# A change to a kernel

A Trainium2 kernel in raw Bass. Each change is traced through the code before it is run; then its result is given, and at the end why.

## The inputs

From the reference program:

~~~python
D_MODEL = 2048
BATCH = 1
SEQ = 256
DEPTH = 1
N_MEM = 256
EPS = 1e-6
CONV_WIDTH = D_MODEL
CONV_K = 31
GLA_HEADS = 4
GLA_DK = D_MODEL // 2
GLA_DV = D_MODEL
GLA_DKH = GLA_DK // GLA_HEADS
GLA_DVH = GLA_DV // GLA_HEADS
GLA_RANK = 16
GLA_TAU = 16.0
CHUNK = 64
MEM_HEADS = 4
MEM_HD = 128
MEM_WIDTH = MEM_HEADS * MEM_HD
N_BRANCH = 3
SPLIT_SIZES = [
    CONV_WIDTH,
    CONV_WIDTH,
    CONV_WIDTH,
    GLA_DK,
    GLA_DK,
    GLA_DV,
    GLA_DV,
    GLA_RANK,
    MEM_WIDTH,
    MEM_WIDTH,
    N_BRANCH * D_MODEL,
]
SPLITS = [int(s) for s in np.cumsum(SPLIT_SIZES)[:-1]]
D_IN = int(sum(SPLIT_SIZES))
_first_inputs = first_inputs
_narrow_inputs = first_inputs
N_HEADS = 16
HEAD_DIM = 128
N_KV_HEADS = 4
KV_REP = N_HEADS // N_KV_HEADS
D_ATTN = N_HEADS * HEAD_DIM
D_KV = N_KV_HEADS * HEAD_DIM
IDX_HEADS = 8
IDX_DIM = 64
TOPK_MAX = 256
Q_BLOCK = 128
SGU_CHUNK = 128
SGU_GROUPS = 16
D_SGU = D_MODEL
SGU_GROUP_DIM = D_SGU // SGU_GROUPS
D_FF = 4 * D_MODEL
def setup_inputs(seed=0):
    out = dict(first_inputs(seed))
    for name, value in second_inputs(seed + 1).items():
        if name != "x":
            out[name + "_2"] = value
    for name, value in third_inputs(seed + 2).items():
        if name != "x":
            out[name + "_3"] = value
    return out
def setup_inputs(seed=0):
    import zlib
    import numpy as np
    out = dict(_drawn_inputs(seed))
    spreads = {}
    factors = {}
    for name, (base, spread) in spreads.items():
        noise = np.random.default_rng([zlib.crc32(name.encode()), seed]).standard_normal(out[name].shape)
        drawn = base * np.exp(spread * noise) if base else spread * noise
        out[name] = __import__('jax').numpy.asarray(drawn.astype(out[name].dtype))
    for name, factor in factors.items():
        out[name] = (out[name] * factor).astype(out[name].dtype)
    return out
~~~

## The kernel

This version passes the check below. Parts that the changes do not touch are left out, as marked.

~~~python
from contextlib import ExitStack
import numpy as np
import concourse.bass as bass
from concourse import mybir
F32 = mybir.dt.float32
F32R = mybir.dt.float32r
ACT = mybir.ActivationFunctionType
ALU = mybir.AluOpType
AX = mybir.AxisListType
P = 128
T = 256
TT = T // P
D = 2048
DC = D // P
# ... lines 15 to 67 left out
def build(nc, ins, out, blocks):
    plan = stream_plan(blocks)
    units = [(name, u, kc, cols) for name, n, kc, cols in plan for u in range(n)]
    with ExitStack() as ctx:
# ... lines 72 to 75 left out
        def twin(name, shape):
            at = -(-nc.sbuf_base // 32) * 32
# ... lines 78 to 85 left out
        Y, Tm = arena[2:4]
# ... lines 87 to 90 left out
        ident = sb("ident", [P, P])
        stat = sb("stat", [P, 4, T])
        small = sb("small", [P, 64])
        psg = ctx.enter_context(nc.psum_tensor("ps_gemm", [P, 4, 512], F32))
        psa = ctx.enter_context(nc.psum_tensor("ps_aux", [P, 4, 512], F32))
        def vec(name, c):
            return vecs[:, bass.ds(c + VEC_AT[name], 1)]
        def pair(hi, lo, a=0, b=DC):
# ... lines 99 to 172 left out
        def prefetch(sp, g0, n):
            g, end = g0 + 2, min(g0 + n + 2, len(units))
# ... lines 175 to 207 left out
        def unit_work(eng, quarter, g0, i2, j, epilogue, split, late, lagged):
            more = g0 + j + 1 + (i2 if type(i2) is int else 0) < len(units)
            at, g = (0, g0 + j + i2) if type(i2) is int else (i2, g0 + j)
# ... lines 211 to 241 left out
        def pe_body(pe, g0, rhs, natural, fresh=None, wide=False):
# ... lines 243 to 245 left out
            def body(i2, j, quarters=range(4)):
# ... lines 247 to 249 left out
                for q in quarters:
                    ring_slot, part, _, n = quarter_of(g0 + j, q)
                    whi, wlo = w_hi[q % 2], ring_lo[ring_slot][:, part]
                    def sweep(passes, first, last):
                        for c in range(TT if natural else cols // cw):
                            bank = psg[:, 2 * slot + c, :]
# ... lines 256 to 267 left out
                    def wide_sweep(first):
                        for c in range(2):
                            bank = psg[:, 2 * slot + c, :]
# ... lines 271 to 289 left out
        class Prod:
# ... lines 291 to 358 left out
            def views(s, i2, j):
                slot = (s.g0 + j) % 2
                ps = tmp2[slot][:, :, :] if s.wide else psg[0:s.rows, 2 * slot:2 * slot + 2, 0:T]
# ... lines 362 to 391 left out
            def half_out(s, act, i2, j):
# ... lines 393 to 395 left out
                nc.scalar.activation(tmp[slot][:, :, :], second, ACT.Copy, scale=s.scale if s.kind == "copy" else 1.0).then_inc(half_copied, 1)
# ... lines 397 to 450 left out
            def act_epilogue(s, act, i2, j):
                if s.kind in DVE_ONLY and not s.wide:
                    return
                slot, ps, d = s.views(i2, j)
# ... lines 455 to 463 left out
                if s.kind in ("copy", "copy_groups"):
                    nc.scalar.activation(d, ps, ACT.Copy, scale=s.scale).then_inc(bank_free, 1)
# ... lines 466 to 493 left out
            def dve(s, dve):
                if s.feeds and len(s.feeds[2]) == 2:
                    g, h = (vecs[:, VEC_AT[x]:VEC_AT[x] + DC] for x in s.feeds[2])
                    nc.vector.tensor_tensor(small[:, 0:DC], g, h, ALU.mult).then_inc(gains_in, 1)
                    dve.wait_ge(gains_in, st.gains.index(s.feeds[2]) + 1)
# ... lines 499 to 512 left out
            def dve_finish(s, dve, i2, j):
                slot, ps, d = s.views(i2, j)
# ... lines 515 to 518 left out
                if s.kind == "scaled":
                    if not s.wide:
                        dve.wait_ge(quarters_done, 4 * i2 + (4 * (s.g0 + j) + 4))
                    nc.vector.scalar_tensor_tensor(out=d, in0=ps, scalar=s.scale, in1=by_token(2), op0=ALU.mult, op1=ALU.mult).then_inc(bank_free, 1)
                    return
                if s.kind == "resid":
                    if not s.wide:
                        dve.wait_ge(quarters_done, 4 * i2 + (4 * (s.g0 + j) + 4))
                    nc.vector.tensor_tensor(d, ps, d, ALU.add).then_inc(bank_free, 1)
# ... lines 528 to 537 left out
                if s.kind == "mul_add":
                    if not s.wide:
                        dve.wait_ge(quarters_done, 4 * i2 + (4 * (s.g0 + j) + 4))
                    nc.vector.tensor_tensor(tmp2[slot][:, :, :], ps, s.src[:, bass.ds(2 * i2 + (2 * j + s.at), 2), :], ALU.mult).then_inc(dve_mid, 1)
# ... lines 542 to 568 left out
        class Run:
            def __init__(s, *args, dve_body=None, loads=(), pre=None, dve_pre=None, loads_after=None, loads_at=1, sp_first=None, ahead=None):
# ... lines 571 to 574 left out
                if loads:
                    (s.loaded,) = stage_sems("loaded")
            def sp(s, sp):
# ... lines 578 to 584 left out
                for src, dst in s.loads:
                    sp.dma_start(dst, ins[src] if type(src) is str else src).then_inc(s.loaded, 16)
# ... lines 587 to 656 left out
        def stage_sems(*names):
            nstage[0] += 1
            return [sem(f"s{nstage[0]}_{n}") for n in names]
        def linker(eng, chain):
            count = [0]
            def link(x):
                count[0] += 1
                x.then_inc(chain, 1)
                eng.wait_ge(chain, count[0])
# ... lines 666 to 670 left out
        sq_ready, sums_done, root_in, root_done, chain, normed = [
            sem("norm_" + n) for n in ("sq_ready", "sums_done", "root_in", "root_done", "dve_chain", "normed")]
# ... lines 673 to 675 left out
        def rms(dve, link, sums, roots, n, ps=None, out=None):
            ps, out = (psa[:, 0, 0:T], stat[:, 3, :]) if ps is None else (ps, out)
            dve.wait_ge(sums_done, sums)
            nc.vector.tensor_scalar(out, ps, 1.0 / (n * P), EPS, ALU.mult, ALU.add).then_inc(root_in, 1)
# ... lines 680 to 685 left out
        def make_split(src, dst, n, gain, split, pick=lambda c: stat[:, 3, :]):
# ... lines 687 to 696 left out
        def chain_linker(dve):
            def link(x):
                linked[0] += 1
                x.then_inc(chain, 1)
                dve.wait_ge(chain, linked[0])
            return link
        def layer_norm_silu(buf, gain, bias, scratch, side, gate, gated, taps_done, then, decays):
# ... lines 704 to 708 left out
            two = lambda ap: ap.rearrange("p (a t) -> p a t", a=1).broadcast_to([P, 2, T])
# ... lines 710 to 812 left out
        def first_product(lead, then, gain, src, split, sums, factors, opening=None, mid=None, loads=(), dve_body=None):
# ... lines 814 to 824 left out
            if mid:
                spill, buf, gain1 = mid
                (spilled,) = stage_sems("spilled")
# ... lines 828 to 922 left out
        class Opening:
            def __init__(s, x, squares, split, gain):
                s.x, s.squares, s.split, s.gain = x, squares, split, gain
                s.x_in = stage_sems(*[f"x_in{q}" for q in range(4)])
                s.vecs_in, s.consts = stage_sems("vecs_in", "consts_in")
# ... lines 928 to 930 left out
            def sp(s, sp):
# ... lines 932 to 937 left out
                sp.dma_start(ident[:, :], ins["ident"]).then_inc(s.consts, 16)
# ... lines 939 to 967 left out
        def last_norm(src, gain, dst, add=None, add_in=None):
# ... lines 969 to 993 left out
        def attention(nh, qk, v, o, pbuf, ptbuf, mask=None, causal=False, side=(), gate=None, split=None, quarters=None, act_first=None, dve_between=None, loads=None, table=None):
            (qk_done, mx_done, exp_done, p_done, chain, tr_done, trc_done, o_done, oc_done) = stage_sems(
# ... lines 996 to 1000 left out
            if gate:
                (gate_sig,) = stage_sems("gate_sig")
# ... lines 1003 to 1007 left out
            blocks = [(s, t) for s in range(TT) for t in range(TT) if not causal or s <= t]
            pflat, ptflat = [[x[:, b, :, :].rearrange("p t s -> p (t s)") for b in range(2)] for x in (pbuf, ptbuf)]
            with stage() as block:
# ... lines 1011 to 1051 left out
                def _(dve):
                    count = [0]
                    def link(x):
                        count[0] += 1
                        x.then_inc(chain, 1)
                        dve.wait_ge(chain, count[0])
                    def maximum(h):
                        dve.wait_ge(qk_done, h + 1)
                        ps = psa[:, h % 2, :].rearrange("p (t s) -> p t s", t=TT)
                        src = ps
# ... lines 1062 to 1070 left out
                        nc.vector.tensor_reduce(small[:, 4 * (h % 2):4 * (h % 2) + 2], src, AX.X, ALU.max, negate=True).then_inc(mx_done, 1)
# ... lines 1072 to 1109 left out
                def _(act):
                    def exps(h):
# ... lines 1112 to 1114 left out
                        for t in range(TT):
                            src = psa[:, h % 2, keys[t]] if mask is None else pflat[h % 2][:, keys[t]]
# ... lines 1117 to 1128 left out
                    for h in range(nh):
# ... lines 1130 to 1138 left out
                        nc.scalar.activation(ptflat[h % 2][:, 0:len(blocks) * P], psa[:, 2, 0:len(blocks) * P], ACT.Copy).then_inc(trc_done, 1)
# ... lines 1140 to 1146 left out
        S = arena
        H = pair(1, 0)
        state = {"x": ins["x_t"]}
        def enter(gain, then, **kw):
# ... lines 1151 to 1156 left out
            src, gain1, feeds, sums = state["left"]
# ... lines 1158 to 1161 left out
        def block_1(own):
# ... lines 1163 to 1166 left out
            U, CV = S[3], S[5]
            (conv_step,) = stage_sems("conv_step")
# ... lines 1169 to 1211 left out
            summed = stage_sems("z_done", "z_abs", "z_log", "decays_in")
# ... lines 1213 to 1217 left out
            M, MH, MQ, MV = S[4], pair(7, 4), S[6], S[5]
# ... lines 1219 to 1230 left out
            X = S[5]
# ... lines 1232 to 1277 left out
        def gla_output(O, CV, M, o_used, top_done):
# ... lines 1279 to 1283 left out
            mem_in, folds = stage_sems("mem_in", "squares_folded")
# ... lines 1285 to 1287 left out
            with stage() as block:
                @block.sync
                def _(sp):
                    gla_z.sp(sp)
                    sp.wait_ge(o_used, 16)
                    sp.dma_start(M[:, :, :], ins["mem_t"]).then_inc(mem_in, 16)
                    gla_out.sp(sp)
                @block.scalar
                def _(act):
# ... lines 1297 to 1312 left out
                    for u in range(gla_out.n):
                        for part in range(4):
                            gla_out.act_part(act, u, part)
                            if u == 1:
                                act.wait_ge(mem_in, 16)
                                nc.scalar.activation(mem_squares[:, 4 * part:4 * part + 4, :], M[:, 4 * part:4 * part + 4, :], ACT.Square).then_inc(sq_ready, 1)
# ... lines 1319 to 1408 left out
        def gated_linear_attention(QK, Vn, masks, stt, tables, decays_in):
# ... lines 1410 to 1412 left out
            diff_ready, exp_ready, links, top_done, ops_ready, levels_done, scores_ready, o_done, o_used = stage_sems(
# ... lines 1414 to 1419 left out
            with stage() as block:
# ... lines 1421 to 1424 left out
                def _(dve):
# ... lines 1426 to 1448 left out
                    def scores(h, t):
                        dve.wait_ge(levels_done, 2 * h + t + 1)
                        ps = psa[:, 2 * t:2 * t + 2, :].rearrange("p b (l t) -> p (b l) t", l=4)
                        link(v.tensor_tensor(sc[t], ps, masks[:, :, :], ALU.mult))
                        v.tensor_reduce(stt[:, t, t * P:(t + 1) * P], sc[t].rearrange("p l t -> p t l"), AX.X, ALU.add).then_inc(scores_ready, 1)
# ... lines 1454 to 1531 left out
                def _(pe):
# ... lines 1533 to 1536 left out
                    for h in range(GLA_HEADS):
# ... lines 1538 to 1562 left out
                        for c in range(4):
                            if c > 1:
                                pe.wait_ge(o_used, 4 * h + c - 1)
                            col, bank = (4 * h + c) * P, psa[:, 1 + 2 * (c % 2), :]
                            nc.tensor.matmul(bank[:, 0:T], Vn[:, 0, col:col + P], stt[:, 0, :], start=True, stop=False)
                            nc.tensor.matmul(bank[:, P:T], Vn[:, 1, col:col + P], stt[:, 1, P:T], start=False, stop=True).then_inc(o_done, 1)
# ... lines 1569 to 1575 left out
        CH = 64
        NCH = T // CH
        def rwkv(own):
            sb = own.sb
            RK, VD, LW, AA = S[2], S[3], S[4], S[5]
            spill_g = nc.dram_tensor("gate_rwkv_spill", (P, DC, T), F32, kind="Internal").ap()
            blk = sb("head_ones", [P, P])
            masks64 = sb("chunk_masks", [P, 2, 2, CH])
# ... lines 1584 to 1592 left out
            steps, tanh_in, tanh_out, low_done, low_used, kk_in, kk_squared, kk_sums, kk_root = stage_sems(
                "dve_steps", "tanh_in", "tanh_out", "lowrank_done", "lowrank_used", "kk_ready", "kk_squared", "kk_sums", "kk_root")
            (stored,) = stage_sems("gate_stored")
# ... lines 1596 to 1720 left out
        def rwkv_scan(own, scan, RK, VD, LW, AA, scan_masks, stored, tables):
            sb = own.sb
            early, late = [[S[7], 0], [S[8], 0]], [[S[6], 0]]
            def carve(slots, n):
                for slot in slots:
                    if slot[1] + n <= DC * T:
                        slot[1] += n
                        return slot[0][:, :, :].rearrange("p c t -> p (c t)")[:, slot[1] - n:slot[1]]
                raise AssertionError("arena is full")
            masks64, m16_ts, m16_st, reset = scan_masks
            def by(ap):
                return ap.rearrange("p (c n) -> p c n", c=NCH)
            def two(ap):
                return ap.rearrange("p (k c n) -> p k c n", k=2, c=NCH)
            def per_chunk(mask):
                return mask.rearrange("p (a n) -> p a n", a=1).broadcast_to([P, NCH, mask.shape[-1]])
            class Dir:
                pass
            dirs = []
            for d in range(2):
# ... lines 1741 to 1747 stand in the diff
                q.tok = carve(early, 256 * (4 - d)).rearrange("p (k c n) -> p k c n", k=4 - d, c=NCH)
                q.EX = carve(early, 1024).rearrange("p (k n) -> p k n", k=4) if d else stat
                q.SQ0 = two(carve(early, 512))
                q.S = by(carve(early, 256))
                q.RT = by(carve(early, 256))
                q.M1 = carve(late, 512).rearrange("p (c k n) -> p c k n", c=NCH, k=2)
                q.M2 = carve(late, 512).rearrange("p (c k n) -> p c k n", c=NCH, k=2)
                q.SQ1 = two(carve(late, 512))
                q.B = [by(carve(late, 256)) for _ in range(2)]
                q.GC = [sb(f"gc{d}{k}", [P, NCH]) for k in range(2)]
                q.TT, q.Z0 = q.SQ1[:, 1], q.RT
                q.W1T, q.U = q.SQ0[:, 0], q.SQ0[:, 1]
                q.ka, q.kf = tmp[d][:, 0, :], tmp[d][:, 1, :]
# ... lines 1761 to 1767 stand in the diff
            act_step = stage_sems("act_step0", "act_step1")
            dve_step = stage_sems("dve_step0", "dve_step1")
            (bonus,) = stage_sems("bonus")
            scan.y_done, scan.y_copied, scan.bonus = y_done, y_copied, bonus
            beside = [Prod("z_mla", H, "copy"), Prod("mla_qkv_a", H, "copy")]
            unit0 = beside[0].g0
            assert beside[0].n + beside[1].n == NC8
            assert unit0 % 2 == 0
            out_banks = (psg[:, 1, 0:T], psa[:, 3, 0:T])
            def product(pe, u, q, piece):
                g = unit0 + u
                slot, part, _, n = quarter_of(g, q)
                whi, wlo = w_hi[q % 2], ring_lo[slot][:, part]
                if piece == 2:
                    pe.wait_ge(lo_ready, n + 1)
                    for c in range(2):
# ... lines 1784 to 1799 left out
            def product_out(act, u):
                act.wait_ge(quarters_done, 4 * (unit0 + u) + 4)
                nc.scalar.activation(LW[:, NC8 + u, :], out_banks[0], ACT.Copy)
                nc.scalar.activation(VD[:, NC8 + u, :], out_banks[1], ACT.Copy).then_inc(bank_free, 1)
            PIECES = {("gram", 1): ((0, 0), (0, 1)), ("d2", 0): ((0, 2), (1, 0)), ("d8", 1): ((1, 1),), ("b8", 1): ((1, 2),), ("n1", 1): ((2, 0),),
                      ("n2", 1): ((2, 1),), ("cz", 1): ((2, 2),), ("tt", 0): ((3, 0),), ("tt", 1): ((3, 1),), ("w", 1): ((3, 2),)}
            STEPS = [("tok", 1, 1), ("gram", 0, 1), ("d2", 1, 0), ("d4", 1, 1), ("d8", 1, 1), ("b8", 0, 1), ("t16", 1, 0),
                     ("n1", 1, 0), ("n2", 1, 0), ("cz", 1, 1), ("tt", 0, 1), ("w", 1, 0)]
            for k in range(NCH):
                if k:
                    STEPS.append((("u", k), 0, 1))
                if k < NCH - 1:
                    STEPS.append((("s", k), 0, 1))
            NS = len(STEPS)
            NA = sum(x[1] for x in STEPS)
            ND = sum(x[2] for x in STEPS)
            def seen(n, col):
                return sum(x[col] for x in STEPS[:n])
# ... lines 1818 to 1825 stand in the diff
                    for c in range(NCH):
                        for R in HALVES:
                            x = mm(out[R, c * CH:(c + 1) * CH], lhs[R, c, :], rhs[R, c, :], start=True, stop=True)
                    return x
# ... lines 1830 to 1848 stand in the diff
                elif name == "d4":
                    each(X0, E2T, E2)
                    each(X1, E2, E2T)
                    x = each(q.Z, E2, q.B[0])
                elif name == "d8":
                    each(X0, DT, Dm)
                    x = each(q.Z, Dm, q.B[1])
                elif name == "b8":
                    x = each(q.Z, E2, q.B[0])
                elif name == "t16":
                    for c in range(NCH):
                        for R in HALVES:
                            x = mm(X0[R, c * CH:(c + 1) * CH], q.B[1][R, c, :], ident[R, R], start=True, stop=True)
                elif name == "n1":
                    each(X0, q.RT, E2T)
                    x = each(X1, E2T, q.RT)
                elif name == "n2":
                    x = each(X0, DT, Dm)
                elif name == "cz":
                    each(q.Z, E2, q.B[1])
                    x = each(q.Y, q.M2[:, :, 0, :], VT)
# ... lines 1870 to 1904 stand in the diff
                    return cp(q.SQ1[:, 0], by(q.X[:, 0:T]))
                if name == "t16":
                    return cp(q.SQ1[:, 1], by(q.X[:, 0:T]))
# ... lines 1908 to 1914 stand in the diff
                x.then_inc(chain, 1)
                dve.wait_ge(chain, links[0])
            def dve_emit(dve, it, d, q, name):
                tt = nc.vector.tensor_tensor
                Z = by(q.Z[:, 0:T])
                if name == "tok":
                    return tt(q.SQ0[:, 0], Z, per_chunk(m16_ts[:, d, :]), ALU.mult)
# ... lines 1922 to 1930 stand in the diff
                    for R in HALVES:
                        x = tt(q.B[0][R], q.SQ0[R, 1], ident[R, R].rearrange("p (a n) -> p a n", a=1).broadcast_to([CH, NCH, CH]), ALU.add)
                    return x
                if name == "d4":
                    return tt(q.B[1], Z, q.B[0], ALU.add)
                if name == "d8":
                    return tt(q.B[0], Z, q.B[1], ALU.add)
                if name == "b8":
                    return tt(q.B[1], Z, q.B[0], ALU.add)
                if name == "cz":
                    return tt(q.B[0], Z, q.B[1], ALU.add)
                if name == "tt":
                    return tt(q.TT, Z, q.B[0], ALU.add)
                c = q.order[name[1]]
                if name[0] == "u":
                    return tt(q.U[:, c, :], q.Y[:, 0:CH], q.U[:, c, :], ALU.add)
                return nc.vector.scalar_tensor_tensor(out=q.S[:, name[1] + 1, :], in0=q.S[:, name[1], :], scalar=q.GC[it % 2][:, c:c + 1],
                                                      in1=q.Z[:, 0:CH], op0=ALU.mult, op1=ALU.add)
            def exponents(dve, it, d):
                v, q = nc.vector, dirs[d]
                lw = channels(LW, 8 * d + it)
# ... lines 1952 to 1960 left out
                v.tensor_copy(q.GC[it % 2][:, :], by(q.ka)[:, :, CH - 1]).then_inc(prep_in[d], 1)
            def exponentials(act, it, d):
                q = dirs[d]
                act.wait_ge(prep_in[d], it + 1)
                nc.scalar.activation(q.EX[:, 3, :], q.EX[:, 0, :], ACT.Exp, scale=RATE).then_inc(prep_exp, 1)
                act.wait_ge(prep_exp, it * 6 + 3 * d + 1)
                nc.scalar.activation(q.EX[:, 0:3, :], q.EX[:, 0:3, :], ACT.Exp, scale=-RATE).then_inc(prep_exp, 1)
                nc.scalar.activation(q.GC[it % 2][:, :], q.GC[it % 2][:, :], ACT.Exp, scale=-RATE).then_inc(prep_exp, 1)
# ... lines 1969 to 1975 left out
            def operands(dve, it, d):
                v, q = nc.vector, dirs[d]
                AR = q.AR[it % 2]
                dve.wait_ge(prep_exp, it * 6 + 3 * d + 3)
# ... lines 1980 to 1984 left out
                v.tensor_tensor(q.bkp[:, 1, :], q.kf, q.EX[:, 2, :], ALU.mult).then_inc(prepared[d], 1)
            def key_bonus(dve, it, end):
# ... lines 1987 to 1993 left out
                v.scalar_tensor_tensor(out=x, in0=x, scalar=2.0, in1=channels(RK, 8 + it), op0=ALU.add, op1=ALU.mult).then_inc(bonus, 1)
                dve.wait_ge(bonus, 3 * it + 2)
                v.scalar_tensor_tensor(out=x, in0=x, scalar=vcol("rwkv_r_k_3", it), in1=channels(RK, it), op0=ALU.mult, op1=ALU.mult).then_inc(bonus, 1)
# ... lines 1997 to 2009 left out
            def first_exps(act):
                for d in range(2):
                    exponentials(act, 0, d)
            scan.first, scan.first_exps = first, first_exps
            with stage() as block:
# ... lines 2015 to 2017 left out
                        p.sp(sp)
                @block.tensor
                def _(pe):
                    pe.wait_ge(started, 1)
                    for quarter, piece in PIECES["gram", 1]:
                        product(pe, 0, quarter, piece)
                    pe.wait_ge(bank_free, unit0 + 2)
                    for it in range(NC8):
                        for n, (name, _, _) in enumerate(STEPS):
                            for d, q in enumerate(dirs):
                                if n == 0:
                                    pe.wait_ge(prepared[d], it + 1)
                                    if it and d == 1:
                                        pe.wait_ge(y_copied, it)
                                if it or seen(n, 1):
                                    pe.wait_ge(act_step[d], it * NA + seen(n, 1))
# ... lines 2034 to 2048 stand in the diff
                        for n, (name, a, _) in enumerate(STEPS):
                            if a:
                                for d, q in enumerate(dirs):
                                    act.wait_ge(pe_step[d], it * NS + n + 1)
                                    act_emit(q, d, name).then_inc(act_step[d], 1)
                            if name == "d2":
                                round_weights(act, 0, unit0 + it, 2)
                            if name == "n1":
                                round_weights(act, 0, unit0 + it, 3)
                            if name == "t16" and it + 1 < NC8:
                                exponentials(act, it + 1, 0)
                            if name == "n2" and it + 1 < NC8:
                                exponentials(act, it + 1, 1)
                        product_out(act, it)
                        for q in range(2):
                            round_weights(act, 0, unit0 + it + 1, q)
                        act.wait_ge(y_done, it + 1)
                        nc.scalar.activation(channels(LW, it), dirs[1].X[:, 0:T], ACT.Copy).then_inc(y_copied, 1)
                @block.vector
                def _(dve):
                    for it in range(NC8):
                        ahead = it + 1 < NC8
                        for n, (name, _, a) in enumerate(STEPS):
                            if a:
                                for d, q in enumerate(dirs):
                                    dve.wait_ge(pe_step[d], it * NS + n + 1)
# ... lines 2075 to 2093 left out
        def rwkv_out(own, scan, blk, RK, VD, LW, AA, spill_g):
# ... lines 2095 to 2097 left out
            (normal, affine, steps) = stage_sems("normal", "affine", "dve_steps")
# ... lines 2099 to 2105 left out
            squared, rooted, p1, p2 = stage_sems("squared", "rooted", "pe_done", "pe_used")
            qk_sq, qk_sums, qk_in, qk_root, qk_raw = stage_sems("qk_squares", "qk_sums", "qk_means", "qk_roots", "qk_raw")
# ... lines 2108 to 2110 left out
            (gate_back,) = stage_sems("gate_back")
            with stage() as block:
                @block.sync
                def _(sp):
                    sp.wait_ge(scan.y_done, NC8)
# ... lines 2116 to 2120 left out
                def _(dve):
# ... lines 2122 to 2134 left out
                    for q in range(4):
                        side.dve_part(dve, 0, q)
                        for c in (2 * q, 2 * q + 1):
                            dve.wait_ge(p1, 2 * c + 2)
                            v.scalar_tensor_tensor(out=G6[:, c, :], in0=psa[:, 2 * (c % 2), 0:T], scalar=-1.0 / 64, in1=YR[:, c, :], op0=ALU.mult, op1=ALU.add)
                            v.tensor_tensor(G7[:, c, :], psa[:, 2 * (c % 2) + 1, 0:T], VD[:, c, :], ALU.mult).then_inc(p2, 1)
# ... lines 2141 to 2188 left out
                def _(pe):
                    for q in range(4):
                        side.pe_quarter(pe, 0, q)
                        if q == 0:
                            pe.wait_ge(scan.y_copied, NC8)
# ... lines 2194 to 2278 left out
        def mla(own):
# ... lines 2280 to 2285 left out
            (steps,) = stage_sems("dve_steps")
            def rotated(dve, prods):
# ... lines 2288 to 2290 left out
                def turn(buf, a, n, step):
                    x, y = buf[:, a:a + n, :], buf[:, a + n:a + 2 * n, :]
                    if step == 0:
                        nc.vector.tensor_tensor(x, x, table(0, n), ALU.mult).then_inc(turned, 1)
                    if step == 1:
                        nc.vector.tensor_tensor(y, y, table(1, n), ALU.mult).then_inc(turned, 1)
                        dve.wait_ge(turned, 4 if buf is RO else 2)
# ... lines 2298 to 2313 left out
            turned, moved_in = stage_sems("turned", "tables_in")
# ... lines 2315 to 2335 left out
        def block_2(own):
            tri = own.sb("causal_t", [P, P])
            w_out = sparse_attention(own, tri)
            X = S[6]
# ... lines 2340 to 2400 left out
        def sparse_attention(own, tri):
# ... lines 2402 to 2417 left out
            scratch = nc.dram_tensor("bias_scratch", (NH, 512), F32, kind="Internal").ap()
            pe_b, act_b, dma_b = stage_sems("bias_done", "bias_copied", "bias_moved")
            idx_done, relu_done, steps, scaled = stage_sems("index_done", "relu_done", "dve_steps", "scaled")
            keys_in, weights_turned = stage_sems("index_keys_in", "index_weights_turned")
            RL = S[7][:, 0:2, :]
            SC = S[7][:, 2:4, :]
            WK = S[7][:, 4:6, :]
# ... lines 2425 to 2427 left out
            with stage() as block:
                @block.sync
                def _(sp):
# ... lines 2431 to 2433 left out
                    for k in range(2):
                        src = bass.AP(tensor=scratch.tensor, offset=scratch.offset + 8 * k * 512, ap=[[1, P], [512, 8], [1, 384]])
                        sp.dma_start(RBv[k], src).then_inc(dma_b, 16)
# ... lines 2437 to 2477 left out
                def _(dve):
# ... lines 2479 to 2503 left out
                    for r in range(TOPK // 8):
                        src = SC if r == 0 else WK
# ... lines 2506 to 2524 left out
            def qk(h, ps):
                for t in range(TT):
                    n = (t + 1) * P
                    at = slice(t * P, t * P + n)
# ... lines 2529 to 2534 left out
            U, VS = S[4], S[7]
            ws = flat(S[5], 0, 8).rearrange("p (g t) -> p g t", g=16)
            bs = flat(S[5], 8, 16).rearrange("p (g t) -> p g t", g=16)
            squared, cubed, gated, gelu_done, ln_steps, ln_in, ln_root, mix_in, mix, mix_step, mixed = stage_sems(
# ... lines 2539 to 2552 left out
            def act_first(act, h):
# ... lines 2554 to 2559 left out
                act.wait_ge(bank_free, (u0 if x is U else v0) + p + 3)
# ... lines 2561 to 2563 left out
            def gelu_end(dve, n):
# ... lines 2565 to 2574 left out
                v.tensor_reduce(part(1), by_group(tm), AX.X, ALU.add).then_inc(gelu_done, 1)
# ... lines 2576 to 2580 left out
            def dve_between(dve, h):
# ... lines 2582 to 2601 left out
                if h == 13:
                    dve.wait_ge(mix_loads, 32)
                    v.tensor_tensor(ws, ws, tri[:, :].rearrange("p (a t) -> p a t", a=1).broadcast_to([P, 16, P]), ALU.mult).then_inc(mix_in, 1)
            (mix_loads,) = stage_sems("mix_loads")
            def loads(sp, qk_done):
                sp.wait_ge(qk_done, 8)
                sp.dma_start(ws, ins["sgu_w"]).then_inc(mix_loads, 16)
                sp.dma_start(bs, ins["sgu_bias"].broadcast_to([P, D]).rearrange("p (g t) -> p g t", g=16)).then_inc(mix_loads, 16)
# ... lines 2610 to 2615 left out
            X = S[6]
            gate_b = Prod("gate_b", H, "gate_add", dst=Q, src=VS, split=(arena_r[3], arena_r[2]), wide=True)
            w_out = Prod("w_out_2", pair(3, 2), "resid", after=True, dst=X, sums=S[4], feeds=(arena_r[1], arena_r[5], ("norm2_g_2",)), wide=True)
            (x_in,) = stage_sems("x_in")
            with stage() as block:
                @block.sync
                def _(sp):
                    sp.wait_ge(qk_done, NH)
                    sp.wait_ge(spilled, 64)
                    sp.dma_start(X[:, :, :], residual).then_inc(x_in, 16)
# ... lines 2626 to 2628 left out
                def _(pe):
                    def mixes(a):
                        if a == 0:
                            pe.wait_ge(mix_in, 3)
                        for g in range(a, min(a + 2, 16)):
                            ps = psa[:, g % 4, :]
# ... lines 2635 to 2638 left out
                            nc.tensor.matmul(ps[:, T:T + P], ones[:, :], ws[:, g, :], start=True, stop=True).then_inc(mix, 1)
# ... lines 2640 to 2664 left out
                def _(dve):
                    link = linker(dve, mix_step)
                    v = nc.vector
                    def mixtures(a):
                        for g in range(a, min(a + 2, 16)):
                            ps = psa[:, g % 4, :]
# ... lines 2671 to 2714 left out
def layout(i):
# ... lines 2716 to 2719 left out
    at = 0
# ... lines 2721 to 2800 left out
    row, col = s % 64, t[:, :64]
    same16 = (row // 16) == (col // 16)
    for d, (after, before) in enumerate(((row < col, row > col), (row > col, row < col))):
# ... lines 2804 to 2826 left out
~~~

## The check

Each version is built for the chip and then run in the instruction-level simulator with its race detector on. The run must end, and the outputs must be finite and agree with the reference within bounds. A version can fail by a data race, a semaphore race, a deadlock, NaN or inf, wrong values, a read of memory that it has not written, or a refusal by the build. The simulator fills memory that was never written with NaN and refuses most reads of bytes that still belong to an earlier tile. The race detector takes semaphore waits and drains, with what follows from them, as order. Queue order serves between TensorE's matmuls and transposes, except in the row-tile case below; on another engine it does not order a compute instruction's write after an earlier compute instruction's read, whatever the distance. It also counts as data races, when nothing orders them, two engines on one PSUM bank and 32-partition quadrant, reads included; two matmuls from different row tiles of one tiling mode into one bank and quadrant; and two Pool instructions in which different Q7 cores both read or both write the same 16 partitions, the cores being counted from each operand's start partition. A wait on an engine's compute instruction covers its earlier compute instructions. Most reads of SBUF or PSUM bytes last written under another tensor's name are refused, padding included.

## Change 1, to the kernel above

~~~diff
--- before.py
+++ after.py
@@ -1741,7 +1741,7 @@
                 q = Dir()
                 ps = (psg, psa)[d]
                 q.X, q.Y, q.Z = [ps[:, b, :] for b in ((2, 3, 0) if d == 0 else (0, 1, 2))]
-                q.XY = ps[:, 2:4, :].rearrange("p b n -> p (b n)") if d == 0 else ps[:, 0:2, :].rearrange("p b n -> p (b n)")
+                q.XY = ps[:, 2:4, :] if d == 0 else ps[:, 0:2, :]
                 q.AR = [carve(early, 512).rearrange("p (c k n) -> p c k n", c=NCH, k=2) for _ in range(2)]
                 q.bk = carve(early, 512).rearrange("p (k n) -> p k n", k=2)
                 q.bkp = tmp2[d][:, :, :]
@@ -1761,7 +1761,7 @@
                 q.order = range(NCH) if d == 0 else range(NCH - 1, -1, -1)
                 dirs.append(q)
             VT = dirs[0].tok[:, 3]
-            prep_exp, chain, y_done, y_copied, started = stage_sems("exponentials", "dve_chain", "y_done", "y_copied", "states_zero")
+            prep_exp, chain, y_done, y_copied, started, y_turned, tiles_turned = stage_sems("exponentials", "dve_chain", "y_done", "y_copied", "states_zero", "y_tiles_turned", "tiles_turned")
             prepared = stage_sems("prepared0", "prepared1")
             prep_in = stage_sems("exponents0", "exponents1")
             pe_step = stage_sems("pe_step0", "pe_step1")
@@ -1818,8 +1818,18 @@
             def channels(buf, c):
                 return buf[:, c, :]
             HALVES = (slice(0, CH), slice(CH, P))
+            def crossed(R, c):
+                return HALVES[1 - HALVES.index(R)] if c % 2 else R
+            def banked(bank2, blocks, n):
+                return bank2[:, :, 0:blocks * 2 * n].rearrange("p a (g n) -> p g a n", n=n)
+            def paired(straight, cross):
+                for pair in zip(straight, cross):
+                    for emit in pair:
+                        for R in HALVES:
+                            x = emit(R)
+                return x
             RATE = float(np.exp(-0.5))
-            def pe_emit(it, q, d, name):
+            def pe_emit(pe, it, q, d, name):
                 mm = nc.tensor.matmul
                 AR = q.AR[it % 2]
                 def each(out, lhs, rhs):
@@ -1830,19 +1840,24 @@
                 Dm, DT, E2, E2T = q.SQ0[:, 0], q.SQ0[:, 1], q.SQ1[:, 0], q.SQ1[:, 1]
                 X0, X1 = q.X[:, 0:T], q.X[:, T:2 * T]
                 if name == "tok":
-                    b = by(q.bk[:, 0, :])
-                    each(q.Z, AR[:, :, 0, :], b)
-                    v = by(channels(VD, it))
-                    for k, src in enumerate((AR[:, :, 0, :], by(q.bkp[:, 0, :]), by(q.bkp[:, 1, :]), v)[0:4 - d]):
-                        for c in range(NCH):
-                            for R in HALVES:
-                                x = mm(q.XY[R, (NCH * k + c) * CH:(NCH * k + c + 1) * CH], src[R, c, :], ident[R, R], start=True, stop=True)
+                    b, v = by(q.bk[:, 0, :]), by(channels(VD, it))
+                    sources = (AR[:, :, 0, :], by(q.bkp[:, 0, :]), by(q.bkp[:, 1, :]), v)[0:4 - d]
+                    def grams(c):
+                        return lambda R: mm(q.Z[crossed(R, c), c * CH:(c + 1) * CH], AR[R, c, 0, :], b[R, c, :], start=True, stop=True)
+                    def turned(k, c):
+                        at = (2 * k + c // 2) * CH
+                        return lambda R: mm(q.XY[crossed(R, c), c % 2, at:at + CH], sources[k][R, c, :], ident[R, R], start=True, stop=True)
+                    by_k = range(len(sources))
+                    paired([grams(0), grams(2)], [turned(0, 1), turned(0, 3)]).then_inc(tiles_turned, 1)
+                    paired([turned(k, c) for k in by_k for c in (0, 2)][:-2], [turned(k, c) for k in by_k[1:] for c in (1, 3)])
+                    pe.wait_ge(tiles_turned, 4 * it + d + 1)
+                    return paired([turned(by_k[-1], 0), turned(by_k[-1], 2)], [grams(1), grams(3)])
                 elif name == "gram":
-                    for k, bank in ((1, q.X), (0, q.Y)):
-                        for c in range(NCH):
-                            for R in HALVES:
-                                x = mm(bank[R, c * P:(c + 1) * P], q.bk[R, k, c * CH:(c + 1) * CH],
-                                       AR[R, c, :, :].rearrange("p k n -> p (k n)"), start=True, stop=True)
+                    def grams(k, c):
+                        at = (2 * k + c // 2) * P
+                        return lambda R: mm(q.XY[crossed(R, c), c % 2, at:at + P], q.bk[R, k, c * CH:(c + 1) * CH],
+                                            AR[R, c, :, :].rearrange("p k n -> p (k n)"), start=True, stop=True)
+                    return paired([grams(k, c) for k in (1, 0) for c in (0, 2)], [grams(k, c) for k in (1, 0) for c in (1, 3)])
                 elif name == "d2":
                     each(X0, DT, Dm)
                     x = each(X1, Dm, DT)
@@ -1870,35 +1885,56 @@
                 elif name == "tt":
                     x = each(q.Z, Dm, q.B[0])
                 elif name == "w":
-                    each(X0, q.tok[:, 0], q.TT)
-                    x = each(X1, q.TT, q.Z0)
+                    def weights(c):
+                        at = c // 2 * CH
+                        return lambda R: mm(q.XY[crossed(R, c), c % 2, at:at + CH], q.tok[R, 0, c, :], q.TT[R, c, :], start=True, stop=True)
+                    paired([weights(0), weights(2)], [weights(1), weights(3)]).then_inc(tiles_turned, 1)
+                    for c in (0, 2, 1, 3):
+                        if c == 1:
+                            pe.wait_ge(tiles_turned, 4 * it + d + 3)
+                        at = (2 + c // 2) * CH
+                        for R in HALVES:
+                            x = mm(q.XY[R, c % 2, at:at + CH], q.TT[R, c, :], q.Z0[R, c, :], start=True, stop=True)
                 elif name[0] == "u":
                     c = q.order[name[1]]
                     for R in HALVES:
-                        x = mm(q.Y[R, 0:CH], q.W1T[R, c, :], q.S[R, name[1], :], start=True, stop=True)
+                        x = mm(q.Y[crossed(R, c), 0:CH], q.W1T[R, c, :], q.S[R, name[1], :], start=True, stop=True)
                 elif name[0] == "s":
                     c = q.order[name[1]]
                     for R in HALVES:
-                        mm(q.Z[R, 0:CH], q.tok[R, 1, c, :], q.U[R, c, :], start=True, stop=False)
+                        mm(q.Z[crossed(R, c), 0:CH], q.tok[R, 1, c, :], q.U[R, c, :], start=True, stop=False)
                     for R in HALVES:
-                        x = mm(q.Z[R, 0:CH], q.tok[R, 2, c, :], VT[R, c, :], start=False, stop=True)
+                        x = mm(q.Z[crossed(R, c), 0:CH], q.tok[R, 2, c, :], VT[R, c, :], start=False, stop=True)
                 return x
-            TERMS = {("s", 0): (("v", 0), ("v", 1)), ("u", 1): (("v", 2), ("v", 3)), ("s", 1): (("u", 0), ("s", 1)), ("u", 2): (("u", 1), ("s", 2)),
-                     ("s", 2): (("u", 2),), ("u", 3): (("s", 3),), "end": (("u", 3),)}
-            def outputs(it, step):
+            TERMS = {("s", 0): (("v", 0, 0), ("v", 0, 1), ("v", 2, 0), ("v", 2, 1)),
+                     ("u", 1): (("v", 1, 0), ("v", 1, 1), ("v", 3, 0), ("v", 3, 1)),
+                     ("s", 1): (("u", 1, 0), ("u", 3, 1)),
+                     ("u", 2): (("u", 0, 0), ("u", 2, 1), ("s", 1, 0), ("s", 2, 1)),
+                     ("s", 2): (("u", 1, 1),),
+                     ("u", 3): (("u", 2, 0), ("s", 2, 0), ("s", 1, 1), ("s", 3, 0), ("s", 0, 1)),
+                     "end": (("u", 0, 1), ("u", 3, 0))}
+            TURNED = {("u", 1): 1, ("u", 2): 2, ("s", 2): 3, ("u", 3): 4}
+            def outputs(pe, it, step):
                 y = dirs[1].X
-                for kind, k in TERMS[step]:
-                    for d, q in enumerate(dirs):
-                        c = k if kind == "v" else q.order[k]
-                        left, right = {"v": (VT[:, c, :], q.M2[:, c, 1, :]), "u": (q.U[:, c, :], q.M1[:, c, 1, :]), "s": (q.S[:, k, :], q.AR[it % 2][:, c, 1, :])}[kind]
-                        for R in HALVES:
-                            x = nc.tensor.matmul(y[R, c * CH:(c + 1) * CH], left[R, :], right[R, :], start=step == ("s", 0) and k == 0 and d == 0,
-                                                 stop=step == "end" and d == 1, skip_group_check=True)
+                if step in TURNED:
+                    pe.wait_ge(y_turned, 5 * it + TURNED[step])
+                for kind, c, d in TERMS[step]:
+                    q = dirs[d]
+                    left, right = {"v": (VT[:, c, :], q.M2[:, c, 1, :]), "u": (q.U[:, c, :], q.M1[:, c, 1, :]),
+                                   "s": (q.S[:, q.order.index(c), :], q.AR[it % 2][:, c, 1, :])}[kind]
+                    if step == "end" and d == 0:
+                        x.then_inc(y_turned, 1)
+                        pe.wait_ge(y_turned, 5 * it + 5)
+                    for R in HALVES:
+                        x = nc.tensor.matmul(y[R if kind == "s" else crossed(R, c), c * CH:(c + 1) * CH], left[R, :], right[R, :],
+                                             start=step == ("s", 0) and c == 0 and d == 0, stop=step == "end" and d == 0, skip_group_check=True)
+                if step in (("s", 0), ("s", 1), ("u", 2), ("s", 2)):
+                    x.then_inc(y_turned, 1)
                 return x
             def act_emit(q, d, name):
                 cp = lambda o, i: nc.scalar.activation(o, i, ACT.Copy)
                 if name == "tok":
-                    return cp(q.tok, q.XY[:, 0:256 * (4 - d)].rearrange("p (k c n) -> p k c n", k=4 - d, c=NCH))
+                    return cp(q.tok.rearrange("p k (g a) n -> p (k g) a n", a=2), banked(q.XY, 4 - d, CH))
                 if name in ("d2", "n1", "d4"):
                     return cp(q.SQ1 if name == "d2" else q.SQ0, two(q.X))
                 if name in ("d8", "n2"):
@@ -1908,7 +1944,7 @@
                 if name == "cz":
                     return cp(q.Z0, by(q.Y[:, 0:T]))
                 if name == "w":
-                    return cp(q.SQ0, two(q.X))
+                    return cp(q.SQ0.rearrange("p k (g a) n -> p (k g) a n", a=2), banked(q.XY, 2, CH))
             links = [0]
             def link(dve, x):
                 links[0] += 1
@@ -1922,9 +1958,9 @@
                 if name == "gram":
                     if it == 0 and d == 0:
                         dve.wait_ge(stored, 64)
-                    m = per_chunk(masks64[:, d, :, :].rearrange("p k t -> p (k t)"))
-                    for bank, M in ((q.X, q.M2), (q.Y, q.M1)):
-                        x = tt(M.rearrange("p c k t -> p c (k t)"), by(bank), m, ALU.mult)
+                    m = masks64[:, d, :, :].rearrange("p (a b k) t -> p a b (k t)", a=1, b=1).broadcast_to([P, 2, 2, P])
+                    for k, M in ((1, q.M2), (0, q.M1)):
+                        x = tt(M.rearrange("p (g a) k t -> p g a (k t)", a=2), banked(q.XY[:, :, k * 2 * P:(k + 1) * 2 * P], 1, P), m, ALU.mult)
                     link(dve, x)
                     link(dve, tt(q.SQ0[:, 1], q.M1[:, :, 0, :], per_chunk(m16_st[:, d, :]), ALU.mult))
                     tt(q.RT, q.M1[:, :, 0, :], q.SQ0[:, 1], ALU.subtract)
@@ -2034,15 +2070,15 @@
                                 results = 0 if name == "gram" else seen(n, 2)
                                 if it or results:
                                     pe.wait_ge(dve_step[d], it * ND + results)
-                                pe_emit(it, q, d, name).then_inc(pe_step[d], 1)
+                                pe_emit(pe, it, q, d, name).then_inc(pe_step[d], 1)
                                 for quarter, piece in PIECES.get((name, d), ()):
                                     if it or name != "gram":
                                         product(pe, it, quarter, piece)
                             if name in TERMS:
-                                outputs(it, name)
+                                outputs(pe, it, name)
                         for d in range(2):
                             pe.wait_ge(dve_step[d], it * ND + ND)
-                        outputs(it, "end").then_inc(y_done, 1)
+                        outputs(pe, it, "end").then_inc(y_done, 1)
                 @block.scalar
                 def _(act):
                     for it in range(NC8):
~~~

### Trace

1. Hunks in order.
 - `q.XY` becomes [P, 2, 512], psg banks 2-3 for d=0 and psa banks 0-1 for d=1.
 - Semaphores `y_turned` and `tiles_turned` are added.
 - `crossed`, `banked` and `paired` are added, and `pe_emit` takes `pe`.
 - "tok" and "gram" send odd chunks to bank 1 of XY and the other partition half, with Z crossed in place for odd chunks.
 - "w" spreads over both XY banks. "u" and "s" cross Y and Z for odd c.
 - `TERMS`, `TURNED` and `outputs` are reordered with waits.
 - The ACT copies for "tok" and "w" and the DVE "gram" products read through `banked`.
 - Call sites pass `pe`.

2. Layout algebra. For odd c the "tok" outputs, `tok` (with VT) and Z, land in the opposite half. "gram" crosses M1 and M2 alike, and SQ0[:,1] and RT come from M1. From "d2" to "tt" every `each` uses operands and output in one physical half, so the crossed layout persists. In "w", `weights(c)` takes tok[R,0,c] and TT[R,c] and writes `crossed(R, c)`, so W1T returns to head order. The second part, TT with Z0, stays in R, so U stays crossed. "u": W1T and S are in head order, output crossed, which matches the U it is added to. "s": tok[R,1], U and VT crossed, output crossed, so Z is in head order and matches S and GC. Outputs: "v" and "u" terms cross back, and "s" terms (S, AR) stay in R. All consistent.

3. Do masks differ between halves? `row, col = s % 64, t[:, :64]` gives rows that repeat every 64 partitions, and `same16` follows row. Swapping halves changes nothing. `ident[R, R]` is an identity for either half.

4. Indices. "tok" writes column (2k + c//2)*64 in bank c%2. `banked(q.XY, 4 - d, CH)` gives g = 2k + c//2, a = c%2: 8 by 2 by 64 for d=0 (512 columns), 6 by 2 by 64 for d=1. The destination merges k (stride 256) with g (stride 128, count 2), which is one stride. Shapes agree. "gram" writes (2k + c//2)*128; the DVE reads columns k*256 to k*256+255 as [P,2,2,128]: k=1 to M2, k=0 to M1. The mask broadcasts to the same shape. "w" writes W1T at c//2*64 and U at 128 + c//2*64; `banked(..., 2, CH)` reads 256 columns per bank, g 0-1 then 2-3. Every read column is written in both halves. Each operand has at most three free dimensions, and the DVE product has one PSUM input.

5. Row tiles in "tok". The Trainium skill's PSUM page says different row tiles may not access one bank and quadrant together. A straight write has row tile 0 on partitions 0-63; a crossed one has row tile 64 there. XY bank 0 holds only even chunks, bank 1 only odd ones. Z is mixed: grams 0 and 2 straight first, grams 1 and 3 crossed last. Between them stands `pe.wait_ge(tiles_turned, 4 * it + d + 1)`, and the increment is on turned(0,3), issued after both straight grams. Are all transposes emitted? For d=0, first turned(0,1),(0,3); the middle zip has 6 straight and 6 crossed; the end has turned(3,0),(3,2). For d=1 the middle is 4 and 4. Both are complete, so `zip` drops nothing.

6. Row tiles in "w". Bank 0 gets weights 0 and 2 straight, then Z0 products 0 and 2 straight. Bank 1 gets weights 1 and 3 crossed, then straight products after `if c == 1: pe.wait_ge(tiles_turned, 4 * it + d + 3)`. Increments per iteration are tok d0, tok d1, w d0, w d1: 1, 2, 3, 4 at it=0; 17 to 20 at it=4; 29 to 32 at it=7 for NC8=8. The waits ask for exactly those values, after the increments in program order. No deadlock, and only PE increments.

7. Row tiles from step to step. Z crossed in "tok" is next written straight in "d4"; PE has waited for `dve_step` including the tok read. Bank 1 crossed by "gram" is next written by "cz" into Y, after the DVE gram result. "w" rewrites bank 1 after ACT's cz copy, counted by `act_step`. u0 writes Y after ACT's w copy, counted too. Later "u" and "s" writes alternate parity, each behind the DVE read of the former result. At the next "tok", `dve_step` >= it*ND covers Y and Z, and for d=1 `y_copied` covers psa bank 0. The w copy now also reads bank Y, but PE cannot rewrite it before act_step. No collision.

8. The output bank psa 0. s0: v0, v2 straight, increment 1. u1: wait 1, v1, v3 crossed. s1: u1/d0, u3/d1 crossed, increment 2. u2: wait 2, all straight (u at c=0 and 2, s terms), increment 3. s2: wait 3, u1/d1 crossed, increment 4. u3: wait 4, u2 straight, four s terms straight. end: u0/d1 straight, increment 5 and wait 5*it+5, then u3/d0 crossed. At it=7 the values run 36 to 40. Every change of row tile is preceded by a wait covering the earlier one, and s1 and the start of end need none, as the parity does not change.

9. Are terms ready? d0 order is 0,1,2,3 and d1 is 3,2,1,0. s1 uses u1/d0 (index 1) and u3/d1 (index 0): PE has waited for the u1 results. u2 uses u2/d1 (index 1) and S[1] of both. s2 uses u1/d1 (index 2). u3 uses u2/d0 (index 2), S[2], and S[3], made in s2 and covered by u3's waits. end uses index 3 of both after `it * ND + ND`. Count: eight v, eight u, six s, none twice; the S[0] terms stay absent because the state starts at zero.

10. Accumulation bits. start holds only for v, c=0, d=0, on both R, clearing bits in all four quadrants of psa bank 0. First writes to other columns then overwrite, and later ones add. Other starts after s0 go to Y and Z banks (psg 3, 0; psa 1, 2); products use psg 1 and psa 3. The "s" pair starts and accumulates on the same half, by the same row tile.

11. SBUF reuse. Outputs at end still read M1 and U, rewritten next iteration only after a later `pe_step`, which covers earlier PE work. AR[it%2] is last read at u3 and alternates by iteration. VT is last read in s2, before the next tok copy.

12. Legality. Output half and operand half may differ: the tensor page takes the row tile from lhsT/rhs and the column tile from the output, at 0/32/64/96. (0,64) and (64,0) are valid. Each matmul carrying `y_turned` or `tiles_turned` is a different one from that carrying `pe_step` or `y_done`. Two more semaphores are needed; the total cannot be formed, since allocation lines are left out.

13. Nothing found fails. The riskiest access is the last crossed write into psa bank 0 at end, closed by `pe.wait_ge(y_turned, 5 * it + 5)`; next is Z in tok, closed by the `tiles_turned` wait. The forecast is a pass, with a small remainder for semaphore space and unseen readers.

Verdict before the run: it passes the check (chance of passing: 87 in 100).

### Result

The version passed the check. It also gave the right result on a Trainium2 chip.

## Why change 1 passed

A near version failed with a data race:

~~~text
PsumBankConflict: PSUM bank conflict (core 0): PE WRITE(ps_gemm) and the earlier PE WRITE(ps_gemm) both use PSUM bank 0, partitions 64-95, and nothing orders them: the earlier instruction is PE instruction #18953 and engine PE is only synchronized with PE instructions through #18931. PSUM collision: two Tensor Engine matmuls from different row tiles (stationary operands at SBUF partitions 64 and 0, tiling mode 64x64) write the same PSUM bank quadrant (partitions 64-127 and 64-127) without ordering. The PE array runs different row tiles of one tiling mode concurrently; on trn2 this is NRT error 1004 (PSUM_COLLISION) at 4 or more fp32 columns per matmul and silently wrong sums at 1-2 columns.
[cut]
~~~

From that version to this one (the hunks that bear on the fault; 3 others are left out):

~~~diff
--- before.py
+++ after.py
@@ -1762,5 +1762,5 @@
                 dirs.append(q)
             VT = dirs[0].tok[:, 3]
-            prep_exp, chain, y_done, y_copied, started, y_turn = stage_sems("exponentials", "dve_chain", "y_done", "y_copied", "states_zero", "y_straight_done")
+            prep_exp, chain, y_done, y_copied, started, y_turned, tiles_turned = stage_sems("exponentials", "dve_chain", "y_done", "y_copied", "states_zero", "y_tiles_turned", "tiles_turned")
             prepared = stage_sems("prepared0", "prepared1")
             prep_in = stage_sems("exponents0", "exponents1")
@@ -1830,5 +1830,5 @@
                 return x
             RATE = float(np.exp(-0.5))
-            def pe_emit(it, q, d, name):
+            def pe_emit(pe, it, q, d, name):
                 mm = nc.tensor.matmul
                 AR = q.AR[it % 2]
@@ -1849,6 +1849,8 @@
                         return lambda R: mm(q.XY[crossed(R, c), c % 2, at:at + CH], sources[k][R, c, :], ident[R, R], start=True, stop=True)
                     by_k = range(len(sources))
-                    return paired([grams(0), grams(2)] + [turned(k, c) for k in by_k for c in (0, 2)],
-                                  [turned(k, c) for k in by_k for c in (1, 3)] + [grams(1), grams(3)])
+                    paired([grams(0), grams(2)], [turned(0, 1), turned(0, 3)]).then_inc(tiles_turned, 1)
+                    paired([turned(k, c) for k in by_k for c in (0, 2)][:-2], [turned(k, c) for k in by_k[1:] for c in (1, 3)])
+                    pe.wait_ge(tiles_turned, 4 * it + d + 1)
+                    return paired([turned(by_k[-1], 0), turned(by_k[-1], 2)], [grams(1), grams(3)])
                 elif name == "gram":
                     def grams(k, c):
@@ -2063,5 +2071,5 @@
                                 if it or results:
                                     pe.wait_ge(dve_step[d], it * ND + results)
-                                pe_emit(it, q, d, name).then_inc(pe_step[d], 1)
+                                pe_emit(pe, it, q, d, name).then_inc(pe_step[d], 1)
                                 for quarter, piece in PIECES.get((name, d), ()):
                                     if it or name != "gram":
~~~

The easiest place to break is Z in "tok". `grams(0)` and `grams(2)` write it straight, while `grams(1)` and `grams(3)` cross halves, so partitions 64-127 are reached from row tile 64 and then from row tile 0. The deciding rule is on the Trainium skill's PSUM page and in the message: matmuls from different row tiles of one tiling mode must not meet in one bank and quadrant, and software must order them.

The passing version puts `.then_inc(tiles_turned, 1)` on `turned(0, 3)`, issued after both straight grams. It then runs `pe.wait_ge(tiles_turned, 4 * it + d + 1)` before the crossed grams.

The near version issued the same matmuls in one `paired` call without that wait. Its message names ps_gemm bank 0, stationary operands at 64 and 0, and outputs both at 64-127. Bank 0 of psg is Z for d=0, so the pair is likely a straight gram of the upper half and a crossed gram of the lower half. PE was synchronized only through #18931, before #18953. Transposes issued in between do not count as order. Other Z writes that change row tile stand behind `dve_step` waits. In the kernel before the change, each half kept its own row tile, so "tok" never mixed two there.

The trace in hindsight. The forecast was right. Step 5 decided it: it found Z mixed in "tok" and closed it with the `tiles_turned` wait, and its zip counts of 6 and 6, 4 and 4 recount correctly. The values 29 to 32 in step 6 and 36 to 40 in step 8 also hold.

Step 7 is false in "u0 writes Y after ACT's w copy": `if k:` leaves out k = 0, so the first such step is `("u", 1)`. Its wait still covers that copy.

Step 13 ranked the last write into psa bank 0 above Z in "tok"; the near run failed in ps_gemm bank 0. The pass settles the doubt about semaphore space and, for the checked inputs, the unseen readers, both of which rested on left-out lines.

To carry over. When a change sends some matmul outputs to the other partition half, list for each PSUM bank and quadrant the row tiles that write it. Wherever the row tile changes within one tiling mode, look for a semaphore wait or an explicit drain that covers the last earlier write, since TensorE issue order does not serve there.
